# A change to a kernel

A Trainium2 kernel in Tile. Each change is traced through the code before it is run; then its result is given, and at the end why.

## The inputs

From the reference program:

~~~python
D_MODEL = 1024
BATCH = 1
SEQ = 512
DEPTH = 2
HEAD_DIM = 64
ROT_DIM = HEAD_DIM // 4
ROPE_THETA = 500000.0
BLOCK = 128
RMS_EPS = 1e-6
LN_EPS = 1e-5
A_HEADS = (D_MODEL // 2) // HEAD_DIM
A_KV_HEADS = 2
A_WINDOW = 128
CONV_CH = D_MODEL // 2
CONV_WIDTH = 31
C_HEADS = (D_MODEL // 2) // HEAD_DIM
DILATED_PAIRS = ((128, 1), (512, 4), (2048, 16))
D_CH = D_MODEL // 2
D_GROUPS = D_CH // HEAD_DIM
CHUNK = 128
D_FF = ((8 * D_MODEL // 3 + 255) // 256) * 256
A_Q = A_HEADS * HEAD_DIM
A_KV = A_KV_HEADS * HEAD_DIM
EVEN_IN = A_Q + 2 * A_KV + 2 * CONV_CH
EVEN_OUT = A_Q + CONV_CH
C_W = C_HEADS * HEAD_DIM
ODD_IN = 3 * C_W + 2 * D_CH
ODD_OUT = C_W + D_CH
N_EVEN = (DEPTH + 1) // 2
N_ODD = DEPTH // 2
kernel_name = 'hybrid_swa_sink_conformer_dilated_gmlp'
_first_inputs = setup_inputs
_narrow_inputs = setup_inputs
~~~

The reference program's inputs, by name, type and shape:

~~~text
x: float32 [1, 512, 1024]
ev_norm_g: float32 [1, 1024]
ev_w_in: float32 [1, 1024, 1792]
ev_sinks: float32 [1, 8]
ev_conv_w: float32 [1, 31, 512]
ev_conv_b: float32 [1, 512]
ev_conv_ln_g: float32 [1, 512]
ev_conv_ln_b: float32 [1, 512]
ev_w_out: float32 [1, 1024, 1024]
od_norm_g: float32 [1, 1024]
od_w_in: float32 [1, 1024, 2560]
od_sgu_ln_g: float32 [1, 512]
od_sgu_ln_b: float32 [1, 512]
od_spatial_w: float32 [1, 8, 128, 128]
od_spatial_b: float32 [1, 8, 128]
od_w_out: float32 [1, 1024, 1024]
ffn_norm_g: float32 [2, 1024]
ffn_w_gate: float32 [2, 1024, 2816]
ffn_w_up: float32 [2, 1024, 2816]
ffn_w_down: float32 [2, 2816, 1024]
final_norm_g: float32 [1024]
~~~

## The kernel

This version passes the check below.

~~~python
from contextlib import ExitStack
import concourse.bass as bass
import concourse.tile as tile
from concourse import mybir
from concourse._compat import with_exitstack
import concourse._compat as _compat
def _warn_once_fixed(msg, *args, **kwargs):
    kwargs.pop("level", None)
_compat.warn_once_per_call_stack = _warn_once_fixed
_compat.log.warn_once_per_call_stack = _warn_once_fixed
bass.log.warn_once_per_call_stack = _warn_once_fixed
F32 = mybir.dt.float32
F32R = mybir.dt.float32r
AF = mybir.ActivationFunctionType
ALU = mybir.AluOpType
P = 128
S = 512
D = 1024
KT = D // P
NF = 22
TAPS = 31
NQ = S // P
RMS_EPS = 1e-6
LN_EPS = 1e-5
NEG = -1e30
FIRST = "k q0 a0 b0".split()
STEPS0 = "k v q0 g0 g1 S0 q1 g2 S1 V0 g3 q2 V1 S2 q3 V2 L S3 A0 A1 A2 V3 B0 B1 B3 B2 A3".split()
NG0 = 2
PT0 = ((4,), (4,), (4,), (4, 2, 3))
POOL_TAPS = (10, 10, 10, 10)
TILES0 = {"k": 4, "v": 5}
for _i in range(4):
    TILES0.update({f"q{_i}": _i, f"a{_i}": 6 + _i, f"b{_i}": 10 + _i})
def order_in0():
    o = [(k, TILES0[n]) for k in range(KT) for n in FIRST]
    for step in STEPS0:
        for n in ("a" + step[1], "b" + step[1]) if step[0] == "g" else (step,):
            if n in TILES0 and n not in FIRST:
                o += [(k, TILES0[n]) for k in range(KT)]
    return o
def order_out0():
    o = []
    for step in STEPS0:
        if step[0] in "AB":
            k = int(step[1]) + (4 if step[0] == "B" else 0)
            o += [(k, n) for n in range(NG0)]
    o += [(k, n) for n in range(NG0, 8) for k in range(8)]
    return o
def order_ffn_in():
    return [(w, k, f) for f in range(NF) for w in range(2) for k in range(KT)]
def order_down():
    return [(k, n) for n in range(8) for k in range(NF)]
def order_in1():
    o = [(k, 16 + j) for k in range(KT) for j in range(4)]
    o += [(k, 12 + j) for j in range(4) for k in range(KT)]
    o += [(k, 8 + j) for k in range(KT) for j in range(4)]
    o += [(k, n) for i in range(4) for n in (i, 4 + i) for k in range(KT)]
    return o
def order_out1():
    o = [(k, n) for n in range(2) for k in (4, 5, 6, 7, 0, 1, 2)]
    o += [(3, n) for n in range(2)]
    o += [(k, n) for n in range(2, 8) for k in (4, 5, 6, 7, 0, 1, 2, 3)]
    return o
COLS = {}
_at = 0
for _n, _w in (("ev_g", 8), ("od_g", 8), ("ffn_g0", 8), ("ffn_g1", 8), ("fin_g", 8),
               ("conv_w", 4 * TAPS), ("conv_b", 4), ("ln_g", 4), ("ln_b", 4)):
    COLS[_n] = _at
    _at += _w
NCOLS = _at
NBLK = 182
TK = dict(schedule_with_timeline_sim=True)
LATER = -3000
@with_exitstack
def trunk_kernel(ctx: ExitStack, tc: tile.TileContext, xT, ws, cols, sinks, sgu_g, sgu_b,
                 spat_wT, spat_b, rope_c, rope_s, ident_d, mask0_d, mask1_d, yT):
    nc = tc.nc
    V, A, G, T = nc.vector, nc.scalar, nc.gpsimd, nc.tensor
    const = ctx.enter_context(tc.tile_pool(name="const", bufs=1))
    keep = ctx.enter_context(tc.tile_pool(name="keep", bufs=1))
    wpool = ctx.enter_context(tc.tile_pool(name="wpool", bufs=4))
    scr = ctx.enter_context(tc.tile_pool(name="scr", bufs=2))
    psum = ctx.enter_context(tc.tile_pool(name="psum", bufs=1, space=bass.MemoryType.PSUM))
    def bank(i, shape=None):
        return psum.tile(shape or [P, S], F32, name=f"bank{i}")
    def sub(eng, out, a, b):
        eng.tensor_tensor(out=out, in0=a, in1=b, op=ALU.subtract)
    RAW_AHEAD, PREP_AHEAD = 3, 3
    st = dict(dma=0, prep=0, tile=0)
    raws, units = {}, {}
    lo_engine = [V]
    def dma_block():
        b = st["dma"]
        raw = wpool.tile([P, 1024], F32, name="raw", bufs=RAW_AHEAD)
        nc.sync.dma_start(raw, ws[b])
        raws[b] = raw
        st["dma"] += 1
    def prep_unit():
        u = st["prep"]
        b, half = divmod(u, 2)
        while st["dma"] <= b:
            dma_block()
        src = raws[b][:, half * 512:half * 512 + 512]
        hi = wpool.tile([P, 512], F32R, name="w_hi", bufs=PREP_AHEAD + 1)
        lo = wpool.tile([P, 512], F32R, name="w_lo", bufs=PREP_AHEAD + 1)
        A.activation(hi, src, AF.Copy)
        sub(lo_engine[0], lo, src, hi)
        units[u] = (hi, lo)
        st["prep"] += 1
        if half:
            del raws[b]
            if st["dma"] < NBLK and st["dma"] <= b + RAW_AHEAD:
                dma_block()
    def next_unit():
        u = st["tile"] // 4
        while st["prep"] < min(2 * NBLK, u + PREP_AHEAD + 1):
            prep_unit()
        return units[u]
    def next_tile():
        t = st["tile"]
        hi, lo = next_unit()
        st["tile"] += 1
        j = t % 4
        if j == 3:
            del units[t // 4]
        return hi[:, j * P:(j + 1) * P], lo[:, j * P:(j + 1) * P]
    def acc3(ps, x, start, stop):
        hi, lo = next_tile()
        xh, xl = x
        T.matmul(ps, hi, xh, start=start, stop=False)
        T.matmul(ps, hi, xl, start=False, stop=False)
        T.matmul(ps, lo, xh, start=False, stop=stop)
    h = [keep.tile([P, S], F32, name=f"h{k}") for k in range(KT)]
    cc = const.tile([P, NCOLS], F32, name="cc")
    nc.sync.dma_start(cc, cols)
    for k in range(KT):
        nc.sync.dma_start(h[k], xT[k])
        if k in (0, 2, 4):
            dma_block()
    ident = const.tile([P, P], F32, name="ident")
    nc.sync.dma_start(ident, ident_d)
    ropeC = const.tile([P, S], F32, name="ropeC")
    nc.sync.dma_start(ropeC, rope_c)
    ropeS = const.tile([P, S], F32, name="ropeS")
    nc.sync.dma_start(ropeS, rope_s)
    ones = const.tile([P, 1], F32, name="ones")
    V.memset(ones, 1.0)
    mhalf = const.tile([P, 4], F32, name="mhalf")
    V.memset(mhalf, -0.5)
    def col(name, j):
        c = COLS[name] + j
        return cc[:, c:c + 1]
    xs = [None] * KT
    norm = {}
    def norm_tile(k, gname, squares=True):
        xh = keep.tile([P, S], F32R, name=f"xh{k}")
        xl = keep.tile([P, S], F32R, name=f"xl{k}")
        g = col(gname, k)
        A.activation(xh, h[k], AF.Copy, scale=g)
        V.scalar_tensor_tensor(xl, h[k], g, xh, op0=ALU.mult, op1=ALU.subtract)
        xs[k] = (xh, xl)
        if squares:
            norm_sq(k)
    def norm_sq(k, eng=None):
        if k == 0:
            norm["acc"] = scr.tile([P, S], F32, name="nacc", bufs=1)
            A.activation(norm["acc"], h[k], AF.Square)
        else:
            sq = scr.tile([P, S], F32, name="sq")
            A.activation(sq, h[k], AF.Square)
            if eng is G:
                G.tensor_add(norm["acc"], norm["acc"], sq)
            else:
                V.tensor_add(norm["acc"], norm["acc"], sq)
    def norm_a(b):
        acc = norm["acc"]
        ms = bank(b)
        for t in range(NQ):
            T.matmul(ms[:, t:t + 1], acc[:, t * P:(t + 1) * P], ones, start=True, stop=True)
        mse = scr.tile([P, 4], F32, name="mse")
        V.tensor_scalar(out=mse, in0=ms[:, 0:4], scalar1=1.0 / D, scalar2=RMS_EPS,
                        op0=ALU.mult, op1=ALU.add)
        rc = scr.tile([P, 4], F32, name="rc")
        G.tensor_tensor(out=rc, in0=mse, in1=mhalf, op=ALU.pow)
        norm["rc"] = rc
    def norm_b(b):
        rc = norm["rc"]
        rp = bank(b)
        for t in range(NQ):
            T.matmul(rp[:, t * P:(t + 1) * P], rc[:, t:t + 1].to_broadcast([P, P]), ident,
                     start=True, stop=True)
        R = scr.tile([P, S], F32, name="R", bufs=1)
        A.activation(R, rp, AF.Copy)
        norm["R"] = R
    def split(src, hi, lo):
        A.activation(hi, src, AF.Copy)
        V.tensor_tensor(out=lo, in0=src, in1=hi, op=ALU.subtract)
    def residual(n, ps, gname):
        V.tensor_add(h[n], h[n], ps)
        norm_tile(n, gname)
    shuf = [8, 9, 10, 11, 12, 13, 14, 15, 0, 1, 2, 3, 4, 5, 6, 7] + list(range(16, 32))
    mpool = [None]
    def rope_tables(pool):
        c1 = pool.tile([P, S], F32, name="c1")
        s1 = pool.tile([P, S], F32, name="s1")
        V.tensor_mul(c1, ropeC, norm["R"])
        V.tensor_mul(s1, ropeS, norm["R"])
        return c1, s1
    def rope(ps, dst, tabs):
        a = mpool[0].tile([P, S], F32, name="ra", bufs=2)
        b = mpool[0].tile([P, S], F32, name="rb", bufs=1)
        V.tensor_mul(a, ps, tabs[0])
        V.stream_shuffle(b, ps, shuf)
        G.tensor_mul(b, b, tabs[1])
        G.tensor_add(dst, a, b)
    def pt_av(items, vap, rl, dst, banks):
        po = bank(5, [P, 8, 64])
        turn = [0]
        def tbank():
            turn[0] += 1
            return bank(banks[turn[0] % len(banks)])
        for c in range(0, len(items), 4):
            grp = items[c:c + 4]
            pt = tbank()
            for x, (u, pap, blk, first, last) in enumerate(grp):
                T.transpose(pt[:, x * P:(x + 1) * P], pap, ident)
            pts = mpool[0].tile([P, S], F32, name="pts", bufs=3)
            w = len(grp) * P
            A.activation(pts[:, :w], pt[:, :w], AF.Copy)
            for x, (u, pap, blk, first, last) in enumerate(grp):
                T.matmul(po[:, u, :], pts[:, x * P:(x + 1) * P], vap(u, blk), start=first, stop=last)
        on = mpool[0].tile([P, NQ, P], F32, name="on", bufs=1)
        V.tensor_mul(on.rearrange("p n (b e) -> p (n b) e", b=2), po,
                     rl[:, :, None].to_broadcast([P, 8, 64]))
        pt = tbank()
        for n in range(NQ):
            T.transpose(pt[:, n * P:(n + 1) * P], on[:, n, :], ident)
        split(pt, oh_[0][dst], ol_[0][dst])
    oh_, ol_ = [None], [None]
    with ExitStack() as mx:
        mp = mx.enter_context(tc.tile_pool(name="mix0", bufs=1))
        mpool[0] = mp
        mask0 = mp.tile([P, 2 * P], F32, name="mask0")
        nc.sync.dma_start(mask0, mask0_d)
        sinkb = mp.tile([P, 8], F32, name="sinkb")
        nc.sync.dma_start(sinkb, bass.AP(tensor=sinks.tensor, offset=sinks.offset, ap=[[0, P], [1, 8]]))
        nsink = mp.tile([P, 8], F32, name="nsink")
        V.tensor_scalar(out=nsink, in0=sinkb, scalar1=-1.0, scalar2=None, op0=ALU.mult)
        cp = [mp.tile([P, TAPS - 1 + S], F32, name=f"cp{j}") for j in range(4)]
        for j in range(4):
            G.memset(cp[j][:, 0:TAPS - 1], 0.0)
        yc = [mp.tile([P, S], F32, name=f"yc{j}") for j in range(4)]
        def conv_tile(j, pool_taps):
            with tc.high_priority(offset=LATER):
                acc = bank(6 + j % 2)
                prod = None
                for t in range(TAPS):
                    src = cp[j][:, t:t + S]
                    w = col("conv_w", j * TAPS + t)
                    if t < pool_taps:
                        p = yc[j] if t == 0 else mp.tile([P, S], F32, name="prod", bufs=3)
                        if t == 0:
                            A.activation(p, src, AF.Identity, bias=col("conv_b", j), scale=w)
                        else:
                            A.activation(p, src, AF.Copy, scale=w)
                            G.tensor_add(yc[j], yc[j], p)
                    elif t == pool_taps:
                        V.tensor_scalar(out=acc, in0=src, scalar1=w, scalar2=None, op0=ALU.mult)
                    else:
                        V.scalar_tensor_tensor(acc, src, w, acc, op0=ALU.mult, op1=ALU.add)
                V.tensor_add(yc[j], yc[j], acc)
        def gemm0(b):
            ps = bank(b)
            for k in range(KT):
                acc3(ps, xs[k], k == 0, k == KT - 1)
            return ps
        def glu(j, pa, pb):
            R = norm["R"]
            a = scr.tile([P, S], F32, name="ga")
            b = scr.tile([P, S], F32, name="gb")
            V.tensor_mul(b, pb, R)
            A.activation(b, b, AF.Sigmoid)
            V.tensor_mul(a, pa, R)
            V.tensor_mul(cp[j][:, TAPS - 1:], a, b)
        first = {n: bank(i) for i, n in enumerate(FIRST)}
        for k in range(KT):
            if k < 5:
                norm_tile(k, "ev_g")
            for n in FIRST:
                acc3(first[n], xs[k], k == 0, k == KT - 1)
            if k == 1:
                lo_engine[0] = G
            if k == 4:
                for q in range(5, KT):
                    norm_tile(q, "ev_g")
                norm_a(6)
            if k == 5:
                norm_b(7)
        tabs = rope_tables(mp)
        turn = [0]
        def gemm_in(n):
            if n in first:
                return first.pop(n)
            turn[0] += 1
            return gemm0((4, 5, 0, 1, 0, 1, 0, 1, 0, 1, 0, 1)[turn[0] - 1])
        kT = mp.tile([P, S], F32, name="kT")
        Vt = mp.tile([P, NQ, P], F32, name="Vt")
        def v_tok(vT):
            pv = bank(5)
            for t in range(NQ):
                T.transpose(pv[:, t * P:(t + 1) * P], vT[:, t * P:(t + 1) * P], ident)
            A.activation(Vt, pv.rearrange("p (t c) -> p t c", t=NQ), AF.Copy)
        oh = [mp.tile([P, S], F32R, name=f"oh{j}") for j in range(8)]
        ol = [mp.tile([P, S], F32R, name=f"ol{j}") for j in range(8)]
        oh_[0], ol_[0] = oh, ol
        def scores0(i, qT):
            Pm = mp.tile([P, 8, 2 * P], F32, name="Pm", bufs=2)
            nm = scr.tile([P, 8], F32, name="nm")
            l = scr.tile([P, 8], F32, name="l")
            for n2 in range(2):
                sb = [bank(2), bank(3)]
                for n1 in range(2):
                    n = 2 * n2 + n1
                    for b in range(2):
                        r = slice(64 * b, 64 * b + 64)
                        lo = max(n - 1, 0) * P
                        w = (n + 1) * P - lo
                        T.matmul(sb[b][:, n1 * 256 + 256 - w:n1 * 256 + 256], qT[r, n * P:(n + 1) * P],
                                 kT[r, lo:lo + w], start=True, stop=True)
                for n1 in range(2):
                    n = 2 * n2 + n1
                    for b in range(2):
                        u = 2 * n + b
                        c0 = P if n == 0 else 0
                        hd = i + 4 * b
                        V.tensor_tensor_reduce(
                            out=Pm[:, u, c0:], in0=sb[b][:, n1 * 256 + c0:n1 * 256 + 256],
                            in1=mask0[:, c0:], scale=-0.125, scalar=nsink[:, hd:hd + 1],
                            op0=ALU.add, op1=ALU.min, accum_out=nm[:, u:u + 1])
            es = scr.tile([P, 8], F32, name="es")
            V.tensor_tensor(out=es.rearrange("p (n b) -> p n b", b=2),
                            in0=nm.rearrange("p (n b) -> p n b", b=2),
                            in1=sinkb[:, i:i + 5:4][:, None, :].to_broadcast([P, NQ, 2]), op=ALU.add)
            for u in range(8):
                c0 = P if u < 2 else 0
                A.activation(Pm[:, u, c0:], Pm[:, u, c0:], AF.Exp, bias=nm[:, u:u + 1], scale=-1.0,
                             accum_out=l[:, u:u + 1])
            A.activation(es, es, AF.Exp)
            rl = scr.tile([P, 8], F32, name="rl")
            V.tensor_add(rl, l, es)
            V.reciprocal(rl, rl)
            return i, Pm, rl
        def values0(i, Pm, rl):
            items = []
            for u in range(8):
                n, b = divmod(u, 2)
                if n:
                    items.append((u, Pm[:, u, 0:P], n - 1, True, False))
                items.append((u, Pm[:, u, P:], n, n == 0, True))
            pt_av(items, lambda u, blk: Vt[:, blk, 64 * (u % 2):64 * (u % 2) + 64], rl, i, PT0[i])
        def conv_norm():
            yn = []
            for t in range(NQ):
                pt = bank(6 + t % 2)
                for j in range(4):
                    T.transpose(pt[:, j * P:(j + 1) * P], yc[j][:, t * P:(t + 1) * P], ident)
                bs = scr.tile([P, 6], F32, name="bs")
                V.bn_stats(bs, pt)
                mv = scr.tile([P, 2], F32, name="mv")
                V.bn_aggr(mv, bs)
                ve = scr.tile([P, 1], F32, name="ve")
                V.tensor_scalar(out=ve, in0=mv[:, 1:2], scalar1=LN_EPS, scalar2=None, op0=ALU.add)
                rs = scr.tile([P, 1], F32, name="rs")
                G.tensor_tensor(out=rs, in0=ve, in1=mhalf[:, 0:1], op=ALU.pow)
                nmr = scr.tile([P, 1], F32, name="nmr")
                V.scalar_tensor_tensor(nmr, mv[:, 0:1], -1.0, rs, op0=ALU.mult, op1=ALU.mult)
                y = mp.tile([P, S], F32, name="yn", bufs=4)
                A.activation(y, pt, AF.Identity, bias=nmr, scale=rs)
                yn.append(y)
            for j in range(4):
                pt = bank(6 + j % 2)
                for t in range(NQ):
                    T.transpose(pt[:, t * P:(t + 1) * P], yn[t][:, j * P:(j + 1) * P], ident)
                cs = scr.tile([P, S], F32, name="ga")
                A.activation(cs, pt, AF.Silu, bias=col("ln_b", j), scale=col("ln_g", j))
                split(cs, oh[4 + j], ol[4 + j])
        qTs, pend, po, ks = {}, {}, [], []
        for step in STEPS0:
            kind, i = step[0], int(step[1:] or 0)
            if kind == "g":
                glu(i, gemm_in(f"a{i}"), gemm_in(f"b{i}"))
                conv_tile(i, POOL_TAPS[i])
            elif kind == "k":
                rope(gemm_in(step), kT, tabs)
            elif kind == "v":
                vT = scr.tile([P, S], F32, name="ga")
                V.tensor_mul(vT, gemm_in(step), norm["R"])
                v_tok(vT)
            elif kind == "q":
                qTs[i] = mp.tile([P, S], F32, name="qT", bufs=2)
                rope(gemm_in(step), qTs[i], tabs)
            elif kind == "S":
                pend[i] = scores0(i, qTs.pop(i))
            elif kind == "V":
                values0(*pend.pop(i))
            elif kind == "L":
                conv_norm()
            else:
                if not po:
                    po = [bank(n) for n in range(NG0)]
                k = i + 4 if kind == "B" else i
                ks.append(k)
                for n in range(NG0):
                    acc3(po[n], (oh[k], ol[k]), len(ks) == 1, len(ks) == 8)
        lo_engine[0] = V
        for n in range(NG0):
            residual(n, po[n], "ffn_g0")
        for n in range(NG0, 8):
            ps = bank(n % 4)
            for k in range(8):
                acc3(ps, (oh[k], ol[k]), k == 0, k == 7)
            residual(n, ps, "ffn_g0")
    def ffn(gnext):
        with ExitStack() as fx:
            fp = fx.enter_context(tc.tile_pool(name="ffn", bufs=1))
            hid = []
            def act(pg, pu):
                f = len(hid)
                R = norm["R"]
                g = scr.tile([P, S], F32, name="ga")
                u = scr.tile([P, S], F32, name="gb")
                V.tensor_mul(g, pg, R)
                A.activation(g, g, AF.Silu)
                V.tensor_mul(u, pu, R)
                V.tensor_mul(u, u, g)
                hh = fp.tile([P, S], F32R, name=f"hh{f}")
                hl = fp.tile([P, S], F32R, name=f"hl{f}")
                split(u, hh, hl)
                hid.append((hh, hl))
            for f in range(NF):
                pg = bank((2 * f) % 6)
                for k in range(KT):
                    acc3(pg, xs[k], k == 0, k == KT - 1)
                if f == 0:
                    norm_a(6)
                pu = bank((2 * f + 1) % 6)
                for k in range(KT):
                    acc3(pu, xs[k], k == 0, k == KT - 1)
                if f == 0:
                    norm_b(7)
                act(pg, pu)
            for n in range(8):
                ps = bank(n % 6)
                for k in range(NF):
                    acc3(ps, hid[k], k == 0, k == NF - 1)
                if gnext is not None:
                    residual(n, ps, gnext)
                else:
                    V.tensor_add(h[n], h[n], ps)
                    norm_sq(n)
    ffn("od_g")
    with ExitStack() as mx:
        mp = mx.enter_context(tc.tile_pool(name="mix1", bufs=1))
        mpool[0] = mp
        mask1 = mp.tile([P, S], F32, name="mask1")
        nc.sync.dma_start(mask1, mask1_d)
        wT = mp.tile([P, 8, P], F32, name="wT")
        nc.sync.dma_start(wT, spat_wT)
        sgB = mp.tile([P, S], F32, name="sgB")
        nc.sync.dma_start(sgB, bass.AP(tensor=sgu_g.tensor, offset=sgu_g.offset, ap=[[0, P], [1, S]]))
        sbB = mp.tile([P, S], F32, name="sbB")
        nc.sync.dma_start(sbB, bass.AP(tensor=sgu_b.tensor, offset=sgu_b.offset, ap=[[0, P], [1, S]]))
        spB = mp.tile([P, 4, P], F32, name="spB")
        for b in range(2):
            nc.sync.dma_start(spB[64 * b:64 * b + 64],
                        bass.AP(tensor=spat_b.tensor, offset=spat_b.offset + b * P,
                                ap=[[0, 64], [2 * P, 4], [1, P]]))
        G.affine_select(out=wT, in_=wT, pattern=[[0, 8], [1, P]], compare_op=ALU.is_ge, fill=0.0,
                        base=0, channel_multiplier=-1)
        def tok_gemm():
            ps = [bank(t) for t in range(NQ)]
            for k in range(KT):
                hi, lo = next_unit()
                st["tile"] += 4
                del units[st["tile"] // 4 - 1]
                xh, xl = xs[k]
                for t in range(NQ):
                    c = slice(t * P, (t + 1) * P)
                    T.matmul(ps[t], xh[:, c], hi, start=(k == 0), stop=False)
                    T.matmul(ps[t], xh[:, c], lo, start=False, stop=False)
                    T.matmul(ps[t], xl[:, c], hi, start=False, stop=(k == KT - 1))
            return ps
        def gemm1(b):
            ps = bank(b)
            for k in range(KT):
                acc3(ps, xs[k], k == 0, k == KT - 1)
            return ps
        pg = tok_gemm()
        norm_a(6)
        u_ps = [gemm1(4)]
        norm_b(7)
        rc, R = norm["rc"], norm["R"]
        gt = mp.tile([P, NQ, S], F32, name="gt")
        mv = scr.tile([P, NQ, 2], F32, name="mv4")
        for t in range(NQ):
            A.activation(gt[:, t, :], pg[t], AF.Gelu_apprx_tanh, scale=rc[:, t:t + 1])
            bs = scr.tile([P, 6], F32, name="bs")
            V.bn_stats(bs, gt[:, t, :])
            V.bn_aggr(mv[:, t, :], bs)
        ve = scr.tile([P, 4], F32, name="ve4")
        V.tensor_scalar(out=ve, in0=mv[:, :, 1], scalar1=LN_EPS, scalar2=None, op0=ALU.add)
        rs = scr.tile([P, 4], F32, name="rs4")
        G.tensor_tensor(out=rs, in0=ve, in1=mhalf, op=ALU.pow)
        uT = [mp.tile([P, S], F32, name=f"uT{j}") for j in range(4)]
        def u_evac(j, ps):
            V.tensor_mul(uT[j], ps, R)
            A.activation(uT[j], uT[j], AF.Gelu_apprx_tanh)
        u_evac(0, u_ps[0])
        for j in range(1, 4):
            ps = gemm1(4 + j % 2)
            u_evac(j, ps)
            t = j - 1
            for t in ([0, 1], [2], [3])[j - 1]:
                V.tensor_scalar(out=gt[:, t, :], in0=gt[:, t, :], scalar1=mv[:, t, 0:1],
                                scalar2=rs[:, t:t + 1], op0=ALU.subtract, op1=ALU.mult)
                V.tensor_mul(gt[:, t, :], gt[:, t, :], sgB)
                V.tensor_add(gt[:, t, :], gt[:, t, :], sbB)
        V.tensor_mul(ropeC, ropeC, R)
        V.tensor_mul(ropeS, ropeS, R)
        tabs = (ropeC, ropeS)
        pv = tok_gemm()
        Vt = mp.tile([P, NQ, S], F32, name="Vt")
        for t in range(NQ):
            A.activation(Vt[:, t, :], pv[t], AF.Copy, scale=rc[:, t:t + 1])
        oh = [mp.tile([P, S], F32R, name=f"oh{j}") for j in range(8)]
        ol = [mp.tile([P, S], F32R, name=f"ol{j}") for j in range(8)]
        oh_[0], ol_[0] = oh, ol
        def mixing(j):
            pm = bank(6 + j % 2)
            for c in range(NQ):
                for b in range(2):
                    g = 2 * j + b
                    T.matmul(pm[64 * b:64 * b + 64, c * P:(c + 1) * P], gt[:, c, 64 * g:64 * g + 64],
                             wT[:, g, :], start=True, stop=True)
            d = scr.tile([P, NQ, P], F32, name="ga")
            V.tensor_tensor(out=d, in0=pm.rearrange("p (c t) -> p c t", c=NQ),
                            in1=spB[:, j, None, :].to_broadcast([P, NQ, P]), op=ALU.add)
            d2 = d.rearrange("p c t -> p (c t)")
            V.tensor_mul(d2, d2, uT[j])
            split(d2, oh[4 + j], ol[4 + j])
        offs = [0, P, 3 * P, 6 * P]
        def scores1(i, qT, kT):
            Pm = [mp.tile([P, 10 * P], F32, name="Pm", bufs=3) for _ in range(2)]
            nm = scr.tile([P, 8], F32, name="nm")
            rl = scr.tile([P, 8], F32, name="rl")
            for n in range(NQ):
                w = (n + 1) * P
                sb = [bank(2), bank(3)]
                for b in range(2):
                    r = slice(64 * b, 64 * b + 64)
                    T.matmul(sb[b][:, :w], qT[r, n * P:w], kT[r, :w], start=True, stop=True)
                for b in range(2):
                    u = 2 * n + b
                    V.tensor_tensor_reduce(
                        out=Pm[b][:, offs[n]:offs[n] + w], in0=sb[b][:, :w],
                        in1=mask1[:, S - w:], scale=-0.125, scalar=3.0e38,
                        op0=ALU.add, op1=ALU.min, accum_out=nm[:, u:u + 1])
                    A.activation(Pm[b][:, offs[n]:offs[n] + w], Pm[b][:, offs[n]:offs[n] + w], AF.Exp,
                                 bias=nm[:, u:u + 1], scale=-1.0, accum_out=rl[:, u:u + 1])
            V.reciprocal(rl, rl)
            return i, Pm, rl
        def values1(i, Pm, rl):
            items = []
            for u in range(8):
                n, b = divmod(u, 2)
                for blk in range(n + 1):
                    c = offs[n] + blk * P
                    items.append((u, Pm[b][:, c:c + P], blk, blk == 0, blk == n))
            def vap(u, blk):
                hd = 2 * i + u % 2
                return Vt[:, blk, 64 * hd:64 * hd + 64]
            pt_av(items, vap, rl, i, (4, 6, 7))
        pend = None
        for i in range(4):
            ps = gemm1(0)
            qT = mpool[0].tile([P, S], F32, name="qT", bufs=2)
            rope(ps, qT, tabs)
            ps = gemm1(1)
            kT = mpool[0].tile([P, S], F32, name="kT", bufs=2)
            rope(ps, kT, tabs)
            if i == 0:
                mixing(0)
                mixing(1)
            if i == 1:
                mixing(2)
                mixing(3)
            if pend is not None:
                values1(*pend)
            pend = scores1(i, qT, kT)
        korder = (4, 5, 6, 7, 0, 1, 2, 3)
        po = [bank(n) for n in range(2)]
        for n in range(2):
            for k in korder[:7]:
                acc3(po[n], (oh[k], ol[k]), k == 4, False)
        values1(*pend)
        for n in range(2):
            acc3(po[n], (oh[3], ol[3]), False, True)
            residual(n, po[n], "ffn_g1")
        for n in range(2, 8):
            ps = bank(n % 4)
            for k in korder:
                acc3(ps, (oh[k], ol[k]), k == 4, k == 3)
            residual(n, ps, "ffn_g1")
    ffn(None)
    norm_a(6)
    norm_b(7)
    for k in range(KT):
        o = scr.tile([P, S], F32, name="ga")
        V.scalar_tensor_tensor(o, h[k], col("fin_g", k), norm["R"], op0=ALU.mult, op1=ALU.mult)
        nc.sync.dma_start(yT[k], o)
def _layout(inputs):
    import numpy as np
    a = {n: np.asarray(v) for n, v in inputs.items()}
    f = np.float32
    def tiles(w):
        k, n = w.shape
        return w.reshape(k // P, P, n // P, P).transpose(0, 2, 1, 3)
    heads = [i + 4 * b for i in range(4) for b in range(2)]
    qcols = np.concatenate([np.arange(hd * 64, hd * 64 + 64) for hd in heads])
    w_in0 = a["ev_w_in"][0]
    w_in0 = w_in0[:, np.concatenate([qcols, np.arange(512, w_in0.shape[1])])]
    w_out0 = a["ev_w_out"][0]
    w_out0 = w_out0[np.concatenate([qcols, np.arange(512, 1024)])]
    def pick(t, order):
        k, n = np.array(order).T
        return t[k, n]
    def ffn(i):
        gu = np.stack([tiles(a["ffn_w_gate"][i]), tiles(a["ffn_w_up"][i])])
        w, k, n = np.array(order_ffn_in()).T
        return [gu[w, k, n], pick(tiles(a["ffn_w_down"][i]), order_down())]
    parts = [pick(tiles(w_in0), order_in0()), pick(tiles(w_out0), order_out0())] + ffn(0)
    parts += [pick(tiles(a["od_w_in"][0]), order_in1()), pick(tiles(a["od_w_out"][0]), order_out1())] + ffn(1)
    ws = np.concatenate(parts)
    ws = ws.reshape(-1, 8, P, P).transpose(0, 2, 1, 3).reshape(NBLK, P, 1024)
    def pc(v):
        return v.reshape(-1, P).T
    cw = a["ev_conv_w"][0].T.reshape(4, P, TAPS).transpose(1, 0, 2).reshape(P, 4 * TAPS)
    cols = np.concatenate([pc(a["ev_norm_g"][0]), pc(a["od_norm_g"][0]), pc(a["ffn_norm_g"][0]),
                           pc(a["ffn_norm_g"][1]), pc(a["final_norm_g"]), cw, pc(a["ev_conv_b"][0]),
                           pc(a["ev_conv_ln_g"][0]), pc(a["ev_conv_ln_b"][0])], axis=1)
    inv = f(500000.0) ** (-np.arange(8, dtype=f) * f(2.0 / 16))
    ang = np.arange(S, dtype=f)[None, :] * inv[:, None]
    c64 = np.ones((64, S), f)
    s64 = np.zeros((64, S), f)
    c64[0:8] = c64[8:16] = np.cos(ang)
    s64[0:8] = -np.sin(ang)
    s64[8:16] = np.sin(ang)
    q = np.arange(P)[:, None]
    d0 = q + P - np.arange(2 * P)[None, :]
    mask0 = np.where((d0 >= 0) & (d0 <= P - 1), 0.0, NEG).astype(f)
    d1 = q + 384 - np.arange(S)[None, :]
    cnt = ((d1 >= 0) * ((d1 <= P).astype(int) + (d1 % 4 == 0) + (d1 % 16 == 0))).astype(int)
    mask1 = np.where(cnt > 0, 8.0 * np.log(np.maximum(cnt, 1)), NEG).astype(f)
    return {
        "xT": a["x"][0].T.reshape(KT, P, S),
        "ws": ws,
        "cols": cols,
        "sinks": a["ev_sinks"][0],
        "sgu_g": a["od_sgu_ln_g"][0],
        "sgu_b": a["od_sgu_ln_b"][0],
        "spat_wT": a["od_spatial_w"][0].transpose(2, 0, 1),
        "spat_b": a["od_spatial_b"][0],
        "rope_c": np.tile(c64, (2, 1)),
        "rope_s": np.tile(s64, (2, 1)),
        "ident_d": np.eye(P, dtype=f),
        "mask0_d": mask0,
        "mask1_d": mask1,
    }
def kernel(**inputs):
    import numpy as np
    import concourse.bacc as bacc
    from concourse.bass_utils import run_bass_kernel_spmd
    nc = bacc.Bacc("TRN2", target_bir_lowering=False, num_devices=1)
    arrays, args = {}, []
    for name, v in _layout(inputs).items():
        v = np.ascontiguousarray(v)
        arrays[f"in_{name}"] = v
        args.append(nc.dram_tensor(f"in_{name}", v.shape, mybir.dt.from_np(v.dtype), kind="ExternalInput").ap())
    out = nc.dram_tensor("out_yT", (KT, P, S), F32, kind="ExternalOutput").ap()
    with tile.TileContext(nc, **TK) as tc:
        trunk_kernel(tc, *args, out)
    r = run_bass_kernel_spmd(nc, [arrays], core_ids=[0])
    yT = np.asarray(r.results[0]["out_yT"])
    return np.ascontiguousarray(yT.reshape(D, S).T)[None]
~~~

## The check

Each version is built for the chip and then run in the instruction-level simulator with its race detector on. The run must end, and the outputs must be finite and agree with the reference within bounds. A version can fail by a data race, a semaphore race, a deadlock, NaN or inf, wrong values, a read of memory that it has not written, or a refusal by the build. The simulator fills memory that was never written with NaN and refuses most reads of bytes that still belong to an earlier tile. Tile gives a tile its slot at its first write; tiles of one tag take their slots in the order in which the code first writes them, while other ready work may be reordered; a deadlock over slots is found when the kernel is built.

## Change 1, to the kernel above

~~~diff
--- before.py
+++ after.py
@@ -24,9 +24,12 @@
 LN_EPS = 1e-5
 NEG = -1e30
 FIRST = "k q0 a0 b0".split()
-STEPS0 = "k v q0 g0 g1 S0 q1 g2 S1 V0 g3 q2 V1 S2 q3 V2 L S3 A0 A1 A2 V3 B0 B1 B3 B2 A3".split()
-NG0 = 2
-PT0 = ((4,), (4,), (4,), (4, 2, 3))
+STEPS0 = "k v q0 g0 S0 V0 g1 q1 S1 V1 g2 q2 S2 V2 g3 q3 S3 V3 A0 A1 A2 A3 X0 X1 X2 X3 B0 B1 B2 B3".split()
+NA0, NX0 = (0, 1), (2, 3, 4, 5)
+NORM_AT = (20, 24)
+PT0 = ((4,), (4,), (4,), (4,))
+WAIT = dict(q=2.0, v=1.2, S=2.4, ST=1.2, TA=1.05, AO=1.2, oh=1.6, LN=1.8, LB=2.0, LO=1.8)
+LN_AT = 118.0
 POOL_TAPS = (10, 10, 10, 10)
 TILES0 = {"k": 4, "v": 5}
 for _i in range(4):
@@ -41,10 +44,10 @@
 def order_out0():
     o = []
     for step in STEPS0:
-        if step[0] in "AB":
+        if step[0] in "ABX":
             k = int(step[1]) + (4 if step[0] == "B" else 0)
-            o += [(k, n) for n in range(NG0)]
-    o += [(k, n) for n in range(NG0, 8) for k in range(8)]
+            o += [(k, n) for n in {"A": NA0, "X": NX0, "B": NA0 + NX0}[step[0]]]
+    o += [(k, n) for n in range(8) if n not in NA0 + NX0 for k in range(8)]
     return o
 def order_ffn_in():
     return [(w, k, f) for f in range(NF) for w in range(2) for k in range(KT)]
@@ -76,6 +79,7 @@
                  spat_wT, spat_b, rope_c, rope_s, ident_d, mask0_d, mask1_d, yT):
     nc = tc.nc
     V, A, G, T = nc.vector, nc.scalar, nc.gpsimd, nc.tensor
+    ctx.enter_context(tc.manual_schedule(engines={mybir.EngineType.PE}))
     const = ctx.enter_context(tc.tile_pool(name="const", bufs=1))
     keep = ctx.enter_context(tc.tile_pool(name="keep", bufs=1))
     wpool = ctx.enter_context(tc.tile_pool(name="wpool", bufs=4))
@@ -130,6 +134,37 @@
         T.matmul(ps, hi, xh, start=start, stop=False)
         T.matmul(ps, hi, xl, start=False, stop=False)
         T.matmul(ps, lo, xh, start=False, stop=stop)
+        seq.tick(0.648)
+    class Seq:
+        def __init__(self):
+            self.t = 0.0
+            self.lines = {}
+        def add(self, line, gen):
+            self.lines.setdefault(line, []).append([self.t, gen])
+        def step(self, q):
+            try:
+                cost, wait = next(q[0][1])
+                self.t += cost
+                q[0][0] = self.t + wait
+            except StopIteration:
+                q.pop(0)
+                if q:
+                    q[0][0] = max(q[0][0], self.t)
+        def tick(self, cost):
+            self.t += cost
+            again = True
+            while again:
+                again = False
+                for q in self.lines.values():
+                    if q and q[0][0] <= self.t:
+                        self.step(q)
+                        again = True
+        def until(self, cond):
+            while not cond():
+                live = [q for q in self.lines.values() if q]
+                self.t = max(self.t, min(q[0][0] for q in live))
+                self.tick(0.0)
+    seq = Seq()
     h = [keep.tile([P, S], F32, name=f"h{k}") for k in range(KT)]
     cc = const.tile([P, NCOLS], F32, name="cc")
     nc.sync.dma_start(cc, cols)
@@ -219,23 +254,35 @@
         def tbank():
             turn[0] += 1
             return bank(banks[turn[0] % len(banks)])
-        for c in range(0, len(items), 4):
-            grp = items[c:c + 4]
+        def trans(grp):
             pt = tbank()
             for x, (u, pap, blk, first, last) in enumerate(grp):
                 T.transpose(pt[:, x * P:(x + 1) * P], pap, ident)
             pts = mpool[0].tile([P, S], F32, name="pts", bufs=3)
             w = len(grp) * P
             A.activation(pts[:, :w], pt[:, :w], AF.Copy)
+            return pts
+        grps = [items[c:c + 4] for c in range(0, len(items), 4)]
+        pts = trans(grps[0])
+        yield 0.43, WAIT["TA"]
+        for g, grp in enumerate(grps):
+            cur = pts
             for x, (u, pap, blk, first, last) in enumerate(grp):
-                T.matmul(po[:, u, :], pts[:, x * P:(x + 1) * P], vap(u, blk), start=first, stop=last)
+                T.matmul(po[:, u, :], cur[:, x * P:(x + 1) * P], vap(u, blk), start=first, stop=last)
+            if g + 1 < len(grps):
+                pts = trans(grps[g + 1])
+                yield 0.86, WAIT["TA"]
         on = mpool[0].tile([P, NQ, P], F32, name="on", bufs=1)
         V.tensor_mul(on.rearrange("p n (b e) -> p (n b) e", b=2), po,
                      rl[:, :, None].to_broadcast([P, 8, 64]))
+        yield 0.43, WAIT["AO"]
         pt = tbank()
         for n in range(NQ):
             T.transpose(pt[:, n * P:(n + 1) * P], on[:, n, :], ident)
         split(pt, oh_[0][dst], ol_[0][dst])
+        done.add(("V", dst))
+        yield 0.43, 0.0
+    done = set()
     oh_, ol_ = [None], [None]
     with ExitStack() as mx:
         mp = mx.enter_context(tc.tile_pool(name="mix0", bufs=1))
@@ -283,19 +330,22 @@
             V.tensor_mul(a, pa, R)
             V.tensor_mul(cp[j][:, TAPS - 1:], a, b)
         first = {n: bank(i) for i, n in enumerate(FIRST)}
+        nt = 0
         for k in range(KT):
             if k < 5:
                 norm_tile(k, "ev_g")
-            for n in FIRST:
-                acc3(first[n], xs[k], k == 0, k == KT - 1)
-            if k == 1:
-                lo_engine[0] = G
             if k == 4:
                 for q in range(5, KT):
                     norm_tile(q, "ev_g")
-                norm_a(6)
-            if k == 5:
-                norm_b(7)
+            for n in FIRST:
+                acc3(first[n], xs[k], k == 0, k == KT - 1)
+                nt += 1
+                if nt == NORM_AT[0]:
+                    norm_a(6)
+                if nt == NORM_AT[1]:
+                    norm_b(7)
+            if k == 1:
+                lo_engine[0] = G
         tabs = rope_tables(mp)
         turn = [0]
         def gemm_in(n):
@@ -306,14 +356,17 @@
         kT = mp.tile([P, S], F32, name="kT")
         Vt = mp.tile([P, NQ, P], F32, name="Vt")
         def v_tok(vT):
+            yield 0.0, WAIT["v"]
             pv = bank(5)
             for t in range(NQ):
                 T.transpose(pv[:, t * P:(t + 1) * P], vT[:, t * P:(t + 1) * P], ident)
             A.activation(Vt, pv.rearrange("p (t c) -> p t c", t=NQ), AF.Copy)
+            yield 0.43, 0.0
         oh = [mp.tile([P, S], F32R, name=f"oh{j}") for j in range(8)]
         ol = [mp.tile([P, S], F32R, name=f"ol{j}") for j in range(8)]
         oh_[0], ol_[0] = oh, ol
         def scores0(i, qT):
+            yield 0.0, WAIT["q"]
             Pm = mp.tile([P, 8, 2 * P], F32, name="Pm", bufs=2)
             nm = scr.tile([P, 8], F32, name="nm")
             l = scr.tile([P, 8], F32, name="l")
@@ -337,6 +390,8 @@
                             out=Pm[:, u, c0:], in0=sb[b][:, n1 * 256 + c0:n1 * 256 + 256],
                             in1=mask0[:, c0:], scale=-0.125, scalar=nsink[:, hd:hd + 1],
                             op0=ALU.add, op1=ALU.min, accum_out=nm[:, u:u + 1])
+                if n2 == 0:
+                    yield 1.1, WAIT["S"]
             es = scr.tile([P, 8], F32, name="es")
             V.tensor_tensor(out=es.rearrange("p (n b) -> p n b", b=2),
                             in0=nm.rearrange("p (n b) -> p n b", b=2),
@@ -349,16 +404,22 @@
             rl = scr.tile([P, 8], F32, name="rl")
             V.tensor_add(rl, l, es)
             V.reciprocal(rl, rl)
-            return i, Pm, rl
-        def values0(i, Pm, rl):
+            pend[i] = Pm, rl, seq.t + 1.5 + WAIT["ST"]
+            yield 1.5, 0.0
+        def values0(i):
+            while i not in pend:
+                yield 0.0, 0.3
+            Pm, rl, at = pend.pop(i)
+            yield 0.0, max(0.0, at - seq.t)
             items = []
             for u in range(8):
                 n, b = divmod(u, 2)
                 if n:
                     items.append((u, Pm[:, u, 0:P], n - 1, True, False))
                 items.append((u, Pm[:, u, P:], n, n == 0, True))
-            pt_av(items, lambda u, blk: Vt[:, blk, 64 * (u % 2):64 * (u % 2) + 64], rl, i, PT0[i])
+            yield from pt_av(items, lambda u, blk: Vt[:, blk, 64 * (u % 2):64 * (u % 2) + 64], rl, i, PT0[i])
         def conv_norm():
+            yield 0.0, max(0.0, LN_AT - seq.t)
             yn = []
             for t in range(NQ):
                 pt = bank(6 + t % 2)
@@ -377,6 +438,7 @@
                 y = mp.tile([P, S], F32, name="yn", bufs=4)
                 A.activation(y, pt, AF.Identity, bias=nmr, scale=rs)
                 yn.append(y)
+                yield 0.43, (WAIT["LN"] if t in (1, 2) else WAIT["LB"] if t == 3 else 0.0)
             for j in range(4):
                 pt = bank(6 + j % 2)
                 for t in range(NQ):
@@ -384,42 +446,47 @@
                 cs = scr.tile([P, S], F32, name="ga")
                 A.activation(cs, pt, AF.Silu, bias=col("ln_b", j), scale=col("ln_g", j))
                 split(cs, oh[4 + j], ol[4 + j])
-        qTs, pend, po, ks = {}, {}, [], []
+                done.add(("L", j))
+                yield 0.43, (WAIT["LO"] if j in (1, 2) else 0.0)
+        qTs, pend, po, ks = {}, {}, {}, {}
         for step in STEPS0:
             kind, i = step[0], int(step[1:] or 0)
             if kind == "g":
                 glu(i, gemm_in(f"a{i}"), gemm_in(f"b{i}"))
                 conv_tile(i, POOL_TAPS[i])
+                if i == 3:
+                    seq.add("L", conv_norm())
             elif kind == "k":
                 rope(gemm_in(step), kT, tabs)
             elif kind == "v":
                 vT = scr.tile([P, S], F32, name="ga")
                 V.tensor_mul(vT, gemm_in(step), norm["R"])
-                v_tok(vT)
+                seq.add("V", v_tok(vT))
             elif kind == "q":
                 qTs[i] = mp.tile([P, S], F32, name="qT", bufs=2)
                 rope(gemm_in(step), qTs[i], tabs)
             elif kind == "S":
-                pend[i] = scores0(i, qTs.pop(i))
+                seq.add("S", scores0(i, qTs.pop(i)))
             elif kind == "V":
-                values0(*pend.pop(i))
-            elif kind == "L":
-                conv_norm()
+                seq.add("V", values0(i))
             else:
-                if not po:
-                    po = [bank(n) for n in range(NG0)]
+                ns = {"A": NA0, "X": NX0, "B": NA0 + NX0}[kind]
                 k = i + 4 if kind == "B" else i
-                ks.append(k)
-                for n in range(NG0):
-                    acc3(po[n], (oh[k], ol[k]), len(ks) == 1, len(ks) == 8)
+                seq.until(lambda: (("L" if kind == "B" else "V"), i) in done)
+                for n in ns:
+                    if n not in po:
+                        po[n], ks[n] = bank(n), 0
+                    ks[n] += 1
+                    acc3(po[n], (oh[k], ol[k]), ks[n] == 1, ks[n] == 8)
         lo_engine[0] = V
-        for n in range(NG0):
+        for n in sorted(po):
             residual(n, po[n], "ffn_g0")
-        for n in range(NG0, 8):
-            ps = bank(n % 4)
-            for k in range(8):
-                acc3(ps, (oh[k], ol[k]), k == 0, k == 7)
-            residual(n, ps, "ffn_g0")
+        for n in range(8):
+            if n not in po:
+                ps = bank(n)
+                for k in range(8):
+                    acc3(ps, (oh[k], ol[k]), k == 0, k == 7)
+                residual(n, ps, "ffn_g0")
     def ffn(gnext):
         with ExitStack() as fx:
             fp = fx.enter_context(tc.tile_pool(name="ffn", bufs=1))
@@ -579,7 +646,8 @@
             def vap(u, blk):
                 hd = 2 * i + u % 2
                 return Vt[:, blk, 64 * hd:64 * hd + 64]
-            pt_av(items, vap, rl, i, (4, 6, 7))
+            for _ in pt_av(items, vap, rl, i, (4, 6, 7)):
+                pass
         pend = None
         for i in range(4):
             ps = gemm1(0)
~~~

### Trace

1. Hunks in order.
 - Constants: new `STEPS0`; `NA0`, `NX0`, `NORM_AT`, `WAIT`, `LN_AT`; `PT0` all `(4,)`.
 - `order_out0`: handles A, X and B steps.
 - `tc.manual_schedule(engines={PE})` is entered over the whole kernel.
 - `acc3` ends with `seq.tick(0.648)`. `Seq` holds lines of generators that run inside ticks.
 - `pt_av` becomes a generator: bank 5 for `po`, bank 4 for `pt` in mix0, tags `pts` (3) and `on` (1).
 - First GEMM loop: `norm_a(6)` and `norm_b(7)` are placed by a count.
 - `v_tok` (bank 5), `scores0` (banks 2, 3), `values0` and `conv_norm` (banks 6, 7) become generators.
 - Step loop: it adds generators to lines L, V and S; A, X and B steps wait by `seq.until`.
 - Tail: residuals over `sorted(po)`, then n = 6, 7 on banks 6, 7.
 - Mix1: drains `pt_av` with a plain `for`.

2. Do the weights still arrive in the order consumed? In `order_out0`, A gives n = 0,1; X gives 2..5; B gives 0..5 for k = 4..7; then n = 6,7 with k = 0..7. Tiles: 8 + 16 + 24 + 16 = 64. The kernel loops `for n in ns` with the same sets and then 6, 7. Each of banks 0..5 gets 4 + 4 = 8 tiles, so `ks[n] == 8` is the stop. For the input projection, both sides walk v, a1, b1, q1, a2, b2, q2, a3, b3, q3. The orders agree.

3. Are the new names bound before use? `acc3` reads `seq` only when called, after `seq = Seq()`. `done = set()` is bound before any generator runs. `pend` is a dict during mix0 and is rebound to `None` only in mix1, when the V line has been exhausted through `until(("V",3) in done)`. The lambda uses `kind` and `i` in the same trip. All are bound.

4. Norm placement. `nt == 20` falls after k = 4, n = b0, and norm tiles 5..7 were written before the k = 4 matmuls. `norm["acc"]` is complete before `norm_a(6)`. `nt == 24` is the end of k = 5, so `rc` has already been produced by V and G. Banks 6 and 7 are otherwise empty there. The four `first` groups sit in banks 0..3, so no accumulation group is cut.

5. Which bank does each later GEMM take? The tuple in `gemm_in`, `(4, 5, 0, 1, 0, 1, 0, 1, 0, 1, 0, 1)`, is not touched. v takes turn 1, bank 4. The next real GEMM is `gemm_in("a1")`, turn 2, bank 5. Then b1 bank 0, q1 bank 1, a2 bank 0, b2 bank 1, q2 bank 0, a3 bank 1, b3 bank 0, q3 bank 1.

6. When does `v_tok` run? `seq.add("V", v_tok(vT))` comes after v's eight ticks; call that time t0. Steps q0 and g0 pop from `first` with no tick. S0 and V0 only add generators. So the first ticks after t0 are those of a1:
 - a1, k = 0: `ps = bank(5)`, three matmuls write it; tick to t0 + 0.648. Line V is due at t0, so `v_tok` starts and yields `0.0, 1.2`; its next time is t0 + 1.848. `scores0` starts and yields 2.0, due at t0 + 2.648.
 - a1, k = 1: t0 + 1.296. Nothing is due.
 - a1, k = 2: t0 + 1.944, past 1.848. `v_tok` resumes: `pv = bank(5)` and four `T.transpose(pv[...])` are emitted.
 - a1, k = 3..7: fifteen further matmuls go to the a1 tile, the older tile of tag `bank5`.

 Small rounding does not change this; 1.944 clears 1.848 by 0.096.

7. Can `pv` get a slot there? Tag `bank5` lies in the PSUM pool with `bufs=1`. The a1 tile took the slot at its first write, k = 0. It is released only after all its accessors: matmuls up to k = 7 and the evacuation `V.tensor_mul(a, pa, R)` in `glu`. That evacuation is written after the whole b1 GEMM, though it needs only a1 itself. So the first transpose into `pv` needs a1's k = 3..7 matmuls to have run first.

8. Could those matmuls pass the transposes? In the former version the PE stream was open to reordering, and `v_tok(vT)` ran outright, before a1 opened bank 5; its pv tile came first in the tag. Now `tc.manual_schedule(engines={mybir.EngineType.PE})` is in force. Its body is not printed, but its name, its engine set and the hand-timed `Seq` mean that PE instructions keep the order in which they are written. The Trainium skill also states that matmuls start and complete in program order. The PE queue is then: a1 k = 0..2, transpose to `pv`, a1 k = 3..7. The transpose waits for the release of a1's tile; the release waits for a1 k = 7, which is behind the transpose. This is a cycle, on every schedule that keeps PE order.

9. Might the tile be taken over early instead, giving a stale access? The slot release depends on all accessors of the tile, those traced after `pv` included, so the slot is not handed over early. The builder would find no instruction able to proceed on PE: a slot deadlock at build.

10. Other interleavings, briefly.
 - `scores0` uses banks 2 and 3 after a0 and b0 were read by `glu`, written earlier; no GEMM holds them until X. S halves reuse 2 and 3 only after their own V reductions, which need no later PE work.
 - `values0` uses banks 5 and 4. The line is FIFO behind `v_tok`, so tiles on bank 5 from this line do not overlap each other, and v's bank 4 is drained by its `V.tensor_mul`. The only GEMM that opens bank 5 before X is a1.
 - `conv_norm` uses banks 6 and 7, after the conv accumulators of those banks, which depend on `cp` from `glu`. The last `glu` is traced before `seq.add("L", ...)`.
 - X opens banks 2..5 only after A3, when V3 is in `done` and S3 has ended. Residuals come after B3. No further cycle shows.

11. In mix1, `for _ in pt_av(...)` emits a group's AV matmuls before the next transposes except the first; banks 4, 6 and 7 rotate and are each copied out by ScalarE. The q/k GEMMs use banks 0 and 1. No overlap is held open across a tile there.

12. Weighing: data order, names and the norm moves close. The fault met first is certain given PE order: the `pv` tile of tag `bank5` is first written inside a1's open accumulation on that single slot. The one uncertain point is the unprinted body of `manual_schedule`; were PE free to reorder, the version could pass. The forecast is a deadlock over slots, found during the build.

Verdict before the run: it deadlocks (chance of passing: 9 in 100).

### Result

The version deadlocked.

~~~text
DeadlockException: Deadlock detected!
Tile w_hi_519 (needed by I-521, InstActivation from kernel.py::110) is waiting for a slot of tag 'w_hi' (without tag= or offset=, a tile's tag is its name) of pool 'wpool' (bufs=4); all of that tag's slots are held by w_hi_336, w_hi_382, w_hi_400, w_hi_482.
Tile bank5_497 (needed by I-498, InstMatmult from kernel.py::362) is waiting for a slot of tag 'bank5' (without tag= or offset=, a tile's tag is its name) of pool 'psum' (bufs=1); all of that tag's slots are held by bank5_481.
Tile raw_564 (needed by I-565, InstDMACopy from kernel.py::99) is waiting for a slot of tag 'raw' (without tag= or offset=, a tile's tag is its name) of pool 'wpool' (bufs=3); all of that tag's slots are held by raw_322, raw_386, raw_486.
If the tiles on a line above must be live at the same time, raise bufs= for their tag or give some of them another tag.
  line 758, in kernel: with tile.TileContext(nc, **TK) as tc:
~~~

## Trying a fix

Step 8 found this fault: bank5_497, needed by I-498 at kernel.py::362, is the `pv` of `v_tok`, and bank5_481 is a1's half-written group, the second turn of `gemm_in`. The w_hi_519 and raw_564 lines are the weight stream backed up behind the stopped PE order. The repair keeps a1 off bank 5; bank 1, drained by q0's `rope`, is free.

~~~diff
--- before.py
+++ after.py
@@ -353,5 +353,5 @@
                 return first.pop(n)
             turn[0] += 1
-            return gemm0((4, 5, 0, 1, 0, 1, 0, 1, 0, 1, 0, 1)[turn[0] - 1])
+            return gemm0((4, 1, 0, 1, 0, 1, 0, 1, 0, 1, 0, 1)[turn[0] - 1])
         kT = mp.tile([P, S], F32, name="kT")
         Vt = mp.tile([P, NQ, P], F32, name="Vt")
~~~

Bank 5 then serves only line V until X, and that line is first in, first out. In bank 1, a1 follows q0, already read by `rope`, and q1 follows a1 after `glu` reads it; neither release needs later PE work. Banks 2, 3, 6 and 7 and the two `Pm` slots show no further cycle. SBUF and PSUM totals stay unchanged. The remaining risk is a fault that the early deadlock hid in the interleaved scores, values or mix1 code. Chance of passing: 87 in 100.

The patched version passed the check.

The build and the simulator bear out the cause; the patched version was not run on a chip. The patch cures the fault: a1 leaves bank 5, so `pv` no longer waits for a group that stands behind it. All of the change stays. Given up is a1's separate bank: a1 now waits for `rope` to read q0 from bank 1, and q1 for `glu` to read a1. Another place is a1 in bank 0 with b1 in bank 1.

## Why change 1 failed

A tile of a tag with one slot can be first written only after every access to the tile before it. Where one engine keeps its written order, no access of the earlier tile on that engine may stand behind that first write. The rule comes from `bufs=1` on the PSUM pool, together with `tc.manual_schedule(engines={mybir.EngineType.PE})`, whose body is not printed; the deadlock agrees with that reading. Before the change, `v_tok(vT)` ran whole before a1 opened bank 5.

On a chip. The build stops while the instructions are being ordered, so no program exists and nothing reaches a chip.

The trace in hindsight. The forecast was right. Steps 6 to 8 decided it: the transposes fall after k = 2, with fifteen a1 matmuls left. Recounted, the weight tiles (8 + 16 + 24 + 16 = 64), the norm counts 20 and 24 and the bank sequence hold.

Step 9's answer on early handover holds, since the a1 tile still held the slot. Step 10 closed the S line without weighing the two `Pm` slots, which `scores0` needs for its reductions. The first build stopped too early to show anything there, but the patched version kept both slots and passed, so they close no cycle in this interleaving.

To carry over. When a change fixes the order of one engine and interleaves generators into an accumulation loop, run their clock by hand. At each resume, check that no tile they first write needs a slot of a tag whose slots are all held by tiles that still need later work of that engine, such as the tile still being accumulated.
